# A change to a kernel

A Trainium2 kernel in Tile. Each change is traced through the code before it is run; then its result is given, and at the end why.

## The inputs

From the reference program:

~~~python
D_MODEL = 1024
BATCH = 1
SEQ = 512
DEPTH = 2
GRID_W = 64
CTX_LEN = 256
Q_BLOCK = 128
EPS = 1e-6
ROPE_BASE = 10000.0
H_A = 8
Q_LORA = 384
KV_LORA = 256
NOPE_A = 64
ROPE_A = 32
V_A = 64
H_B = 4
DH_B = 64
V_B = 2 * DH_B
D_FF = 2816
CONV_W = 3
QKV_B = H_B * 2 * DH_B
IN_W = Q_LORA + KV_LORA + ROPE_A + 3 * QKV_B + 2 * D_MODEL
N_EVEN = (DEPTH + 1) // 2
N_ODD = DEPTH // 2
POOL_WINDOWS = (2, 4, 8, 16)
POOL_GROUPS = 4
POOL_WIDTH = D_MODEL // 2
POOL_GDIM = POOL_WIDTH // POOL_GROUPS
SGU_GROUPS = 4
SGU_WIDTH = D_MODEL // 2
SGU_GDIM = SGU_WIDTH // SGU_GROUPS
SGU_CHUNK = 128
EVEN_IN = POOL_WIDTH + 2 * SGU_WIDTH
EVEN_MIX = POOL_WIDTH + SGU_WIDTH
NSA_HEADS = 8
NSA_KV_GROUPS = 2
NSA_HPG = NSA_HEADS // NSA_KV_GROUPS
NSA_HEAD_DIM = 64
NSA_WIDTH = NSA_HEADS * NSA_HEAD_DIM
NSA_KV_WIDTH = NSA_KV_GROUPS * NSA_HEAD_DIM
CMP_BLOCK = 32
CMP_STRIDE = 16
CMP_HIDDEN = 128
SEL_BLOCK = 64
SEL_TOPK = 16
WINDOW = 512
FORCE_SCORE = 1.0e4
ROPE_THETA = 500000.0
def setup_inputs(seed=0):
    out = dict(first_inputs(seed))
    for name, value in second_inputs(seed + 1).items():
        if name != "x":
            out[name + "_2"] = value
    return out
def setup_inputs(seed=0):
    import zlib
    import numpy as np
    out = dict(_drawn_inputs(seed))
    spreads = {}
    factors = {'g_mix': 8.0,
     'g_ffn': 3.745,
     'g_q': 8.0,
     'g_kv': 8.0,
     'lam_q1': 7.201,
     'lam_k1': 8.0,
     'lam_q2': 6.692,
     'lam_k2': 7.873,
     'g_sub': 8.0,
     'conv_b': 8.0,
     'ev_sgu_ln_b_2': 6.504,
     'od_cmp_k_pos_2': 8.0}
    for name, (base, spread) in spreads.items():
        noise = np.random.default_rng([zlib.crc32(name.encode()), seed]).standard_normal(out[name].shape)
        drawn = base * np.exp(spread * noise) if base else spread * noise
        out[name] = __import__('jax').numpy.asarray(drawn.astype(out[name].dtype))
    for name, factor in factors.items():
        out[name] = (out[name] * factor).astype(out[name].dtype)
    return out
~~~

## The kernel

This version passes the check below. Parts that the changes do not touch are left out, as marked.

~~~python
import contextlib
import itertools
import math
import numpy as np
import concourse.bass as bass
import concourse.tile as tile
from concourse import mybir
F32 = mybir.dt.float32
F32R = mybir.dt.float32r
I32 = mybir.dt.int32
BF16 = mybir.dt.bfloat16
AF = mybir.ActivationFunctionType
# ... lines 13 to 16 left out
D = 1024
KD = 8
T = 512
TC = 256
TJ = T + TC
L = 2
# ... lines 23 to 28 left out
COLS = {}
# ... lines 30 to 51 left out
def _units(w, ktiles, cols):
    a = w.reshape(-1, 128, w.shape[1])[ktiles][:, :, cols]
    return np.ascontiguousarray(a.transpose(1, 0, 2)).reshape(128, -1)
# ... lines 55 to 65 left out
        for m0 in range(0, KD, step):
            out.append(np.concatenate([_units(w, np.arange(k0, k0 + nk), np.arange(m * 128, m * 128 + 128))
                                       for m in range(m0, m0 + step)], axis=1))
    return out
def _rope_perm():
    r = np.arange(128)
    q, s, i = r // 32, (r % 32) // 16, r % 16
    return s * 64 + 16 * q + i
def _layout(inp):
    g = {k: np.asarray(v) for k, v in inp.items()}
    a = {}
    a["xT"] = np.ascontiguousarray(g["x"][0].T.reshape(KD, 128, T))
# ... lines 78 to 84 stand in the diff
        u = []
        o_ckv, o_kr, o_dq, o_dk, o_dv, o_ga, o_gb = 384, 640, 672, 1184, 1696, 2208, 3232
        ga, gb = _mtiles(w, np.arange(o_ga, o_gb)), _mtiles(w, np.arange(o_gb, o_gb + D))
        for m in range(KD):
            u += [ga[m], gb[m]]
        u += _wide(w, np.arange(o_dv, o_ga))
        dq, dk = _mtiles(w, np.arange(o_dq, o_dk)), _mtiles(w, np.arange(o_dk, o_dv))
        for h in range(H_B):
            u += [dq[h], dk[h]]
        u += _mtiles(w, np.arange(0, o_ckv)) + _mtiles(w, np.arange(o_ckv, o_kr))
        kr = np.arange(o_kr, o_dq)
        u += _mtiles(w, np.concatenate([np.arange(o_kr - 64, o_kr), kr, kr[_swap(32, 8)]]))
        w_in.append(np.stack(u))
        uq, ukv = g["w_uq"][l], g["w_ukv"][l]
        qu = []
        for p in range(4):
            parts = []
            for h in (2 * p, 2 * p + 1):
                b = h * 96
                r = np.arange(b + 64, b + 96)
                parts.append(_units(uq, np.arange(3), np.concatenate([np.arange(b, b + 96), r[_swap(32, 8)]])))
            kn = np.concatenate([np.arange(h * 128, h * 128 + 64) for h in (2 * p, 2 * p + 1)])
            parts.append(_units(ukv, np.arange(2), kn))
            qu.append(np.concatenate(parts, axis=1))
# ... lines 109 to 112 left out
        w_br.append(np.stack([np.concatenate([ba[m], bb[m]], axis=1) for m in range(KD)]))
# ... lines 114 to 117 left out
    for n, v in (("w_in", w_in), ("w_quk", w_quk), ("w_va", w_va), ("w_br", w_br), ("w_out", w_out),
                 ("w_up", w_up), ("w_down", w_down)):
        a[n] = np.stack(v)
    a["lam"] = np.ascontiguousarray(np.stack([g["lam_q1"], g["lam_q2"], g["lam_k1"], g["lam_k2"]], axis=1))
    w = g["ev_w_in_2"][0]
    a["ev_in"] = np.stack(_mtiles(w, np.arange(0, 1024)) + _wide(w, np.arange(1024, 1536)))
    a["ev_pool"] = np.ascontiguousarray(g["ev_pool_w_2"][0].transpose(1, 0, 2)).reshape(128, 512)
    a["sgu_wT"] = np.ascontiguousarray(g["ev_sgu_w_2"][0].transpose(2, 0, 1)).reshape(128, 512)
    a["sgu_bias"] = np.ascontiguousarray(g["ev_sgu_b_2"][0])
# ... lines 127 to 155 left out
    a["cmp_pos"] = np.ascontiguousarray(np.stack(
        [g[f"od_cmp_{n}_pos_2"][0].reshape(16, 128).T for n in ("k", "v")], axis=1)).reshape(128, 32)
    wo = g["od_w_out_2"][0]
    rows = np.concatenate([np.arange(h * 64, h * 64 + 64) for j in range(4) for h in (j, 4 + j)]
                          + [np.arange(512, 1024)])
    a["od_out"] = np.stack(_mtiles(wo[rows]))
    a["pos"] = np.ascontiguousarray(g["positions_2"].astype(np.int32))
    cols = np.zeros((128, NCOLS), np.float32)
    def put(name, v):
        c0, n = COLS[name]
        cols[:, c0:c0 + n] = v.reshape(n, 128).T
# ... lines 167 to 189 left out
def _constants():
    a = {}
    a["ident"] = np.eye(128, dtype=np.float32)
    t = np.arange(T)
    rows, colsp = (t // 64).astype(np.float32), (t % 64).astype(np.float32)
    def axial(dr):
        q = dr // 4
        f = (np.float32(10000.0) ** (-np.arange(q, dtype=np.float32) / np.float32(q))).astype(np.float32)
        ang = np.stack([(rows if d < 2 * q else colsp) * f[d % q] for d in range(dr)])
# ... lines 199 to 213 left out
    tq = np.arange(T).reshape(4, 128)
    ok = (n[None, None, :] * 16 + 31 <= tq[:, :, None]) & (n < 31)
    a["cmp_mask"] = np.where(ok, 0, -1.0e30).astype(np.float32).transpose(1, 0, 2).reshape(128, 128)
# ... lines 217 to 225 left out
    a["pool_inv"] = inv.reshape(128, 64)
    return a
class Build:
    def __init__(self, nc, tc, io, stop=None):
        self.nc, self.tc, self.io, self.stop = nc, tc, io, stop
    def col(self, name, j=0, n=1):
        c0, _ = COLS[name]
        return self.cols[:, c0 + j:c0 + j + n]
    def small(self, n=8):
        return self.sm.tile([128, n], F32, name="sm", tag=f"sm{n}", bufs=12)
    def weights(self, ap, n=1024, spare=False, pool=False, raw=None):
        nc = self.nc
        if raw is None:
            raw = self.wp.tile([128, 1024], F32, name="wraw", tag="raw", bufs=self.nw[0])
        nc.sync.dma_start(raw[:, :n], ap)
        if spare and self.joint:
            hi, lo = (self.p6.tile([128, 2 * TJ], F32R, name="wspare", tag="u6", bufs=self.n6) for _ in range(2))
        elif spare:
            hi, lo = (self.p4.tile([128, 2 * T], F32R, name="wspare", tag="u4", bufs=self.n4) for _ in range(2))
        else:
            hi = self.wp.tile([128, 1024], F32R, name="whi", tag="whi", bufs=self.nw[1])
            lo = self.wp.tile([128, 1024], F32R, name="wlo", tag="wlo", bufs=self.nw[1])
        with self.ahead_by(self.W["pri"][self.phase]):
            nc.scalar.activation(hi[:, :n], raw[:, :n], AF.Copy)
            (nc.gpsimd if pool else nc.vector).tensor_sub(lo[:, :n], raw[:, :n], hi[:, :n].bitcast(F32))
        return hi, lo
    def ahead_by(self, n):
        return self.tc.high_priority(offset=n) if n else contextlib.nullcontext()
    def split(self, dst, src, rows=slice(0, 128), c=slice(None), scale=None, srows=None):
# ... lines 255 to 263 left out
    def mm(self, out, w, x, wcols, xcols, first, last, wrows=slice(0, 128), xrows=slice(0, 128)):
# ... lines 265 to 295 left out
    def parts(self, u):
        return u[:, 0, :], u[:, 1, :]
    def psJ(self):
        return self.pp.tile([128, 1024], F32, name="psJ", tag="J", bufs=self.banks[0])
    def psM(self):
        return self.pp.tile([128, 512], F32, name="psM", tag="M", bufs=self.banks[1])
    @contextlib.contextmanager
    def psum(self, *banks):
        with self.tc.tile_pool(name="pp", bufs=1, space=PSUM) as pp:
# ... lines 305 to 324 left out
    def prods(self, units, K, cs, ks=range(KD), first=True, last=True):
        for i, k in enumerate(ks):
            x = self.parts(K[k])
            for pieces, w, w0 in units:
                wc = slice(w0 + k * 128, w0 + k * 128 + 128)
                for a, b in ((0, 0), (0, 1), (1, 0)):
                    for c in cs:
                        for ps, c0, c1 in pieces:
                            lo, hi = max(c.start, c0), min(c.stop, c1)
                            if lo < hi:
                                self.nc.tensor.matmul(ps[:, lo - c0:hi - c0], w[a][:, wc], x[b][:, lo:hi],
                                                      start=first and i == 0 and a == b,
                                                      stop=last and i == len(ks) - 1 and a == 1)
            yield
    @staticmethod
    def run_all(g):
        for _ in g:
            pass
    def beside(self, main, side):
        for _ in main:
            next(side, None)
        self.run_all(side)
    def first_units(self, src, banks):
        ahead, self.ahead = self.ahead, []
# ... lines 349 to 355 left out
    def finish(self, units, K, ks, segs, take, chain, pace, nxt=(), end=None):
        nxt = iter(nxt)
# ... lines 358 to 373 left out
    def square(self, st, x, c, last, scale=1.0):
# ... lines 375 to 381 left out
        first = c.start not in st["n"]
# ... lines 383 to 395 left out
    def spread(self, r, n):
        row = self.psM()
        self.rowcast(row, r, n)
        return row[:, :n * 128]
    def ada(self, l, order, conds, slot):
        nc = self.nc
        for i, j in enumerate(order):
            raw = slot()
# ... lines 404 to 407 left out
    def ada_block(self, l, j, cnd, raw, pool=False):
        nc = self.nc
        m = self.mod[cnd][l][:, j:j + 1]
        if pool:
            nc.gpsimd.tensor_mul(raw, raw, self.silu[cnd])
            nc.scalar.activation(raw, raw, AF.Copy, scale=0.5, accum_out=m)
        else:
            nc.vector.scalar_tensor_tensor(self.junk, raw, 0.5, self.silu[cnd], op0=ALU.mult, op1=ALU.mult, accum_out=m)
        nc.vector.tensor_add(m, m, self.col(f"b_ada{l}", j))
    def step(self, n=1):
        for _ in range(n):
# ... lines 419 to 424 left out
    def silus(self):
        new = lambda: self.p4.tile([128, 1024], F32, name="silu", tag="p4", bufs=self.n4)
        self.junk, self.silu = new(), [new(), new()]
        for cnd, s in enumerate(self.silu):
            for half in range(2):
                ps = self.psM()
                for k in range(4):
                    c = self.cc[:, 2, 2 * (4 * half + k) + cnd:2 * (4 * half + k) + cnd + 1]
                    self.nc.tensor.transpose(ps[:, k * 128:k * 128 + 128], c.to_broadcast([128, 128]), self.ident)
                self.nc.scalar.activation(s[:, half * T:half * T + T], ps, AF.Copy)
# ... lines 435 to 448 left out
    def lin(self, ps, w, H, n, nk=KD, w0=0, wm=128, rows=128):
# ... lines 450 to 458 left out
    def gates(self, l, H, n, pre, out, apart=0):
        nc = self.nc
        w = {}
        def fetch(i):
            if i < len(jobs):
                w[i] = self.weights(self.io["w_in"][l, jobs[i][0]])
        def part(i, j, pieces, get):
            t = self.t3()
            def done(c0, c1, ps):
                nc.scalar.activation(t[:, c0:c1], ps, AF.Tanh, scale=0.5)
                if len(out) == j:
                    out.append(self.dp.tile([128, TJ], F32, name="gate", tag="gate", bufs=2 * KD))
                if c1 == pieces[-1][1]:
                    nc.scalar.dma_start(out[j][:, pieces[0][0]:c1], t[:, pieces[0][0]:c1])
            if get is not None:
                done(0, T, get)
                yield
            else:
                fetch(i + 1)
                yield from self.project(w.pop(i), H, n, done, pieces=pieces)
        lat, ctx = (0, T), (T, TJ)
        lone = max(apart, len(pre))
# ... lines 481 to 506 left out
    def project(self, w, H, n, done, nk=KD, w0=0, pieces=((0, T), (T, TJ))):
# ... lines 508 to 569 left out
        for half, r in ((0, lo), (1, up)):
# ... lines 571 to 577 left out
        for half, r, o in ((0, lo, up), (1, up, lo)):
# ... lines 579 to 655 left out
    def b_norm(self, l, h, nq):
# ... lines 657 to 669 left out
        for c0, c1 in ((0, T), (T, TJ)):
            if c0 < nq:
                row = self.psM()
# ... lines 673 to 679 left out
    def a_inputs(self, l, H, nq):
        nc = self.nc
        raw, acc2 = [], self.t3()
# ... lines 683 to 707 left out
        row = self.psJ()
        self.rowcast(row, r, 6)
        ckv = []
        for m in range(2):
            nc.vector.scalar_tensor_tensor(raw[m], raw[m], self.col(f"g_kv{l}", m), row[:, :TJ], op0=ALU.mult,
                                           op1=ALU.mult)
            u = self.u6()
            self.split(u, raw[m])
            ckv.append(u)
        kb = [self.u6() for _ in range(4)]
        for k in kb:
            self.split(k, kr[64:96], rows=slice(64, 96))
# ... lines 720 to 722 left out
        ps = self.psM()
        self.colsum(ps, acc, nq // 128)
        rq = self.rsqrt(ps[:, :nq // 128], nq // 128, 1.0 / 384, EPS)
        qscale = self.small()
# ... lines 727 to 729 left out
    def a_cq(self, l, m, H, nq, cq, acc):
        nc = self.nc
        w = self.weights(self.io["w_in"][l, 28 + m])
        u, s = self.u6(), acc if m == 0 else self.t3()
        def done(c0, c1, ps):
            self.split(u, ps, c=slice(c0, c1), scale=self.col(f"g_q{l}", m))
# ... lines 736 to 740 left out
    def a_project(self, l, p, nq):
        nc, a = self.nc, self.a
        w = self.weights(self.io["w_quk"][l, p])
        def done(c0, c1, ps):
            for i in range(2):
                self.split(a["kb"][(2 * p + i) % 4], ps[i * 64:i * 64 + 64], rows=slice(0, 64), c=slice(c0, c1))
        yield from self.project(w, a["ckv"], TJ, done, nk=2, w0=768)
        for i in range(2):
            t, s, q = self.t3(), self.t3(), self.u6()
            def done(c0, c1, ps):
                if c0:
                    self.split(q, ps[:96], rows=slice(0, 96), c=slice(c0, c1))
# ... lines 753 to 756 left out
                self.split(q, t[:96, :T], rows=slice(0, 96), c=slice(0, T))
# ... lines 758 to 765 left out
    def a_scores(self, h, nq):
        nc, a = self.nc, self.a
        a["P"][h] = []
        for t in range(4):
            S = self.psJ()
            self.a_score(S, h, t * 128, self.LAT)
            c = self.small()
# ... lines 773 to 776 left out
            nc.scalar.activation(P, S[:, :TJ], AF.Exp, bias=c[:, 1:2], scale=qs, accum_out=c[:, 2:3])
# ... lines 778 to 781 left out
        if nq > T:
            S = self.psJ().rearrange("p (a b) -> p a b", a=2)
            for t in range(2):
                self.a_score(S[:, t], h, T + t * 128, self.CTX)
            c = self.small()
# ... lines 787 to 789 left out
            for t in range(2):
                nc.scalar.activation(P[:, t * TC:t * TC + TC], S[:, t, :TC], AF.Exp, bias=c[:, 2 + t:3 + t],
# ... lines 792 to 798 left out
    def a_values(self, h, V, nq):
# ... lines 800 to 806 left out
        def done(o, c0, c1):
            nc.scalar.activation(s[:64, c0:c1], o[64:128, :c1 - c0], AF.Copy)
            nc.vector.tensor_add(oa[r, c0:c1], o[0:64, :c1 - c0], s[:64, c0:c1])
        o = self.psM()
# ... lines 811 to 815 left out
        if nq > T:
            o = self.psM()
# ... lines 818 to 827 left out
    def weave(*gens):
        live = [[0, i, *g] for i, g in enumerate(gens)]
        got = [None] * len(gens)
        while live:
            x = min(live, key=lambda x: x[4][0] + (x[4][1] - x[4][0]) * (x[0] + 0.5) / x[3] if len(x) > 4 else (x[0] + 0.5) / x[3])
            try:
                next(x[2])
                x[0] += 1
            except StopIteration as e:
                got[x[1]] = e.value
                live.remove(x)
        return got
    @staticmethod
    def part(gen, n):
        yield from itertools.islice(gen, n)
    def attention(self, l, H, nq, gates, per):
        io, weave = self.io, self.weave
        self.phase = 1
        V = weave((self.values(lambda k2: self.weights(io["w_in"][l, 16 + k2]), KD, H, 1), 20))[0]
        self.b_setup(nq)
        weave((self.b_project(l, 0, H, nq), 34))
        W = self.W
        ns, nv = (11, 8) if nq > T else (9, 7)
        for h in range(H_B):
            todo = [(self.b_scores(l, h, nq), ns, W["bs"])]
            if h:
                todo.append((self.b_values(l, h - 1, V[h - 1], nq), nv, W["bv"]))
            if h > 1:
                todo.append((self.b_norm(l, h - 2, nq), 2, W["bn"]))
            if h + 1 < H_B:
                todo.append((self.b_project(l, h + 1, H, nq), 34 if nq > T else 26, W["bp"]))
            else:
                inputs = self.a_inputs(l, H, nq)
                n = 97 if nq > T else 73
                todo.append((self.part(inputs, W["ai"]), W["ai"], W["aw"]))
            todo.append((self.part(gates, per * W["g"][l][1 + h]), per * W["g"][l][1 + h], W["gw"]))
            weave(*[x for x in todo if x[1]])
        weave((self.b_values(l, H_B - 1, V[H_B - 1], nq), nv, W["bw"]), (inputs, n - W["ai"]),
              (self.b_norm(l, H_B - 2, nq), 2, W["bn"]))
        self.run_all(gates)
        self.phase = 2
        weave((self.a_project(l, 0, nq), 16), (self.b_norm(l, H_B - 1, nq), 2, W["bn"]))
        V = weave((self.values(lambda k2: self.weights(io["w_va"][l]), 2, self.a["ckv"], 2), 10))[0]
        ns, nv = (5, 8) if nq > T else (4, 8)
        for h in range(H_A):
            todo = [(self.a_scores(h, nq), ns, W["as"])]
            if h:
                todo.append((self.a_values(h - 1, V[(h - 1) // 2], nq), nv, W["av"]))
            if h % 2 == 1 and h + 1 < H_A:
                todo.append((self.a_project(l, (h + 1) // 2, nq), 16 if nq > T else 10, W["ap"]))
            weave(*todo)
        OB = [b["o"] for b in self.b]
        merge_b = weave((self.merge_b(l, OB, nq), 5), (self.a_values(H_A - 1, V[3], nq), nv))[0]
# ... lines 881 to 887 stand in the diff
            t = self.tt()
            self.nc.sync.dma_start(t[:, :n], d[:, :n])
            u = self.uu()
            self.split(u, t[:, :n], c=slice(0, n))
            out.append(u)
        return out
    def merge_b(self, l, OB, n):
        ob = self.fetch_heads(OB, n)
        w = [self.weights(self.io["w_br"][l, m]) for m in range(2)]
        if n > T:
            pb = [self.out(n) for _ in range(2)]
        else:
            j = self.psJ()
            pb = [[(j[:, i * T:i * T + T], 0, T)] for i in range(2)]
        yield
        yield from self.prods([(pb[i], w[i], 512) for i in range(2)], ob, [slice(0, n)], range(4))
        return ob, w, pb
    def merge(self, l, OA, G, n, ob, w2, pb2, xsrc, segs, chain, nxt):
        nc, io = self.nc, self.io
# ... lines 907 to 909 left out
        M = []
        def gated(m, pa, pb):
# ... lines 912 to 914 left out
            for g, pieces in ((gb, pb), (ga, pa)):
                for ps, c0, c1 in pieces:
                    nc.vector.scalar_tensor_tensor(g[:, c0:c1], g[:, c0:c1], 1.0, ps, op0=ALU.add, op1=ALU.mult)
# ... lines 918 to 921 left out
        pa2 = [self.out(n, True) for _ in range(2)]
        self.run_all(self.prods([(pa2[i], w2[i], 0) for i in range(2)], oa, full, range(4)))
        for m in range(2):
            gated(m, pa2[m], pb2[m])
        for m in range(2, KD):
            w = self.weights(io["w_br"][l, m])
            pa, pb = self.out(n, m % 2), self.out(n, m % 2)
            self.run_all(self.prods([(pb, w, 512)], ob, full, range(4)))
            self.run_all(self.prods([(pa, w, 0)], oa, full, range(4)))
            gated(m, pa, pb)
        X, st = [], self.stat()
        def take(m, ps, c, last):
            nc.vector.scalar_tensor_tensor(X[m][:, c], ps, self.mod[c.start >= T][l][:, 16 + m:17 + m], X[m][:, c],
                                           op0=ALU.mult, op1=ALU.add)
            self.square(st, X[m][:, c], c, last)
        def unit(m):
# ... lines 938 to 940 left out
            return self.weights(io["w_out"][l, m])
# ... lines 942 to 948 left out
        self.run_all(self.prods([(pieces[m], w[m], 0) for m in range(2)], M, full))
        for m in range(2):
            whole(m, pieces[m])
        for m in range(2, 5):
            w = unit(m)
            p = self.out(n, m % 2)
            self.run_all(self.prods([(p, w, 0)], M, full))
            whole(m, p)
        self.finish([(m, unit(m), 0) for m in range(5, KD)], M, range(KD), segs, take, chain(X, st), 4, nxt)
        return X
    def mod_chain(self, l, X, st, gain, sc, sh, H):
        nc = self.nc
        def chain(c):
            if not H:
                H.extend(self.uu() for _ in range(KD))
            mod = self.mod[c.start >= T][l]
            ps, n = self.sums(st, c)
            r = self.rsqrt(ps, n, 1.0 / D, EPS)
            a = self.small()
            nc.vector.scalar_tensor_tensor(a, mod[:, sc * 8:sc * 8 + 8], 1.0, self.col(f"{gain}{l}", 0, 8), op0=ALU.add,
# ... lines 969 to 971 left out
            row = self.spread(r, n)
            for m in range(KD):
                t, u = self.tt(), H[m]
                nc.vector.scalar_tensor_tensor(t[:, c], X[m][:, c], a[:, m:m + 1], row, op0=ALU.mult, op1=ALU.mult)
                shc = mod[:, sh * 8 + m:sh * 8 + m + 1]
                nc.scalar.activation(u[:, 0, c], t[:, c], AF.Identity, bias=shc)
                nc.vector.scalar_tensor_tensor(u[:, 1, c], t[:, c], shc, u[:, 0, c].bitcast(F32), op0=ALU.add,
                                               op1=ALU.subtract)
                yield
        return chain
    def conv_ffn(self, l, H, X, n, segs, segs2, take, chain, nxt, end=None):
        nc, io = self.nc, self.io
        full = [slice(0, n)]
        def conv(c, pieces):
            t = self.tt()
            for ps, c0, c1 in pieces:
                nc.scalar.activation(t[:, c0:c1], ps, AF.Identity, bias=self.col(f"conv_b{l}", c),
                                     scale=self.col(f"conv_w1{l}", c))
                nc.vector.scalar_tensor_tensor(t[:, c0 + 1:c1], ps[:, :-1], self.col(f"conv_w0{l}", c),
                                               t[:, c0 + 1:c1], op0=ALU.mult, op1=ALU.add)
                nc.vector.scalar_tensor_tensor(t[:, c0:c1 - 1], ps[:, 1:], self.col(f"conv_w2{l}", c),
                                               t[:, c0:c1 - 1], op0=ALU.mult, op1=ALU.add)
# ... lines 994 to 996 left out
        first = self.first_units([io["w_up"][l, i] for i in range(len(banks))], banks)
        self.start(first, H, segs)
        unit = 0
        for k0, nk in BLOCKS:
            hid = []
            for j in range(k0, k0 + nk):
                ts = []
                for half in range(2):
                    if first:
                        pieces = first.pop(0)[0]
                    else:
                        w = self.weights(io["w_up"][l, 2 * j + half])
                        self.step(2)
                        pieces = self.out(n, half)
                        self.run_all(self.prods([(pieces, w, 0)], H, full))
                    ts.append(conv(j + half * NFF, pieces))
# ... lines 1013 to 1015 left out
                nc.vector.scalar_tensor_tensor(s[:, :n], s[:, :n], 1.0, ta[:, :n], op0=ALU.add, op1=ALU.mult)
# ... lines 1017 to 1022 left out
            for m0 in range(0, 0 if tail else KD, step):
                w = self.weights(io["w_down"][l, unit])
                unit += 1
                for i0 in range(0, step, 2):
                    outs = [(self.out(n, i), w, (i0 + i) * nk * 128) for i in range(2)]
                    self.run_all(self.prods(outs, hid, full, range(nk)))
                    for i in range(2):
                        m = m0 + i0 + i
                        for ps, c0, c1 in outs[i][0]:
                            nc.vector.scalar_tensor_tensor(X[m][:, c0:c1], ps, self.mod[c0 >= T][l][:, 40 + m:41 + m],
                                                           X[m][:, c0:c1], op0=ALU.mult, op1=ALU.add)
        self.finish(self.halves(io["w_down"][l], unit), hid, range(4), segs2, take, chain, 2, nxt, end)
    def halves(self, src, unit):
        w = [self.weights(src[unit + i], spare=i == 3) for i in range(4)]
        return [(2 * i + h, w[i], 512 * h) for i in range(4) for h in range(2)]
    def lambdas(self):
        nc = self.nc
        self.nlam, self.gsub = [], []
        for l in range(L):
            t = self.t3()
            nc.sync.dma_start(t[:, :256], self.io["lam"][l:l + 1].rearrange("o a b -> o (a b)").to_broadcast([128, 256]))
            c = self.cp.tile([128, 8], F32, name=f"lam{l}")
            nc.vector.tensor_mul(t[:, 256:384], t[:, 0:128], t[:, 128:256])
            nc.vector.reduce_sum(c[:, 0:2], t[:, 256:384].rearrange("p (a b) -> p a b", a=2), axis=AX.X)
            nc.scalar.activation(c[:, 2:4], c[:, 0:2], AF.Exp)
            li = 0.8 - 0.6 * math.exp(-0.3 * l)
            nc.vector.tensor_sub(c[:, 4:5], c[:, 3:4], c[:, 2:3])
            nc.vector.tensor_scalar(c[:, 5:6], c[:, 4:5], -li, None, op0=ALU.add)
            nc.vector.tensor_scalar(c[:, 6:7], self.col(f"g_sub{l}"), 1.0 - li, None, op0=ALU.mult)
            self.nlam.append(c[:, 5:6])
            self.gsub.append(c[:, 6:7])
    def first_block(self):
        nc, tc, io = self.nc, self.tc, self.io
        self.phase = 0
        cc = self.cc = self.cp.tile([128, 3, 2 * KD], F32, name="ccol")
# ... lines 1058 to 1064 stand in the diff
        def raw6():
            return self.p6.tile([128, 2 * TJ], F32, name="araw", tag="u6", bufs=self.n6)[:, :1024]
# ... lines 1067 to 1083 stand in the diff
                        nc.tensor.matmul(ps[:4, c], parts[:, k].rearrange("p a c -> p (a c)"), w[a][:, c],
                                         start=k + a == 0, stop=k + a == KD)
# ... lines 1086 to 1148 stand in the diff
            if l == 0:
                pass
            else:
                xs = []
                for m in range(KD):
                    d = self.dp.tile([128, T], F32, name="xs", tag="xs", bufs=KD)
                    nc.gpsimd.dma_start(d, X[m][:, :T])
                    xs.append(d)
                pre = self.first_units([io["w_in"][l, i] for i in range(3)], [[(self.psM(), 0, T)] for _ in range(3)])
                self.start(pre, H, [lat])
            G, done, per = [], self.W["g"][l][0], 16 if n > T else 8
# ... lines 1160 to 1166 stand in the diff
                gates = self.gates(l, H, n, pre, G)
                done = 3 + (done - 3) * 8
            self.weave((self.part(gates, done), done), (self.side_steps(), 33))
            if l == 0:
                for name in ("rope_bc", "rope_bs", "rope_a"):
                    nc.sync.dma_start(getattr(self, name), io[name])
                self.lambdas()
            OA, OB, merge_b = self.attention(l, H, n, gates, per)
            if l == L - 1:
                self.second_pools()
                merge_b = self.fetch_heads(OB, n), *merge_b[1:]
            def xsrc(m, x):
                if l == 0:
                    nc.sync.dma_start(x[:, :T], io["xT"][m])
                    nc.sync.dma_start(x[:, T:], io["ctxT"][m])
# ... lines 1182 to 1184 left out
            def norm(X, st):
                return self.mod_chain(l, X, st, "g_ffn", 4, 3, H)
            segs = [ctx, lat] if l == 0 else [A, B]
            X = self.merge(l, OA, G, n, *merge_b, xsrc, segs, norm, [io["w_up"][l, i] for i in range((1, 3)[l])])
            if l == 0:
                self.silus()
                self.side = itertools.chain(self.ada(1, sixths(1, 0), (0, 1), raw),
                                            self.ada(1, sixths(2, 4, 3, 5), (0,), raw))
                st = self.stat()
                Hn = []
                def take(m, ps, c, last):
                    nc.vector.scalar_tensor_tensor(X[m][:, c], ps, self.mod[c.start >= T][l][:, 40 + m:41 + m],
                                                   X[m][:, c], op0=ALU.mult, op1=ALU.add)
                    self.square(st, X[m][:, c], c, last)
                self.conv_ffn(l, H, X, n, segs, [lat, ctx], take, self.mod_chain(1, X, st, "g_mix", 1, 0, Hn),
                              [io["w_in"][1, i] for i in range(2)])
# ... lines 1201 to 1204 left out
            else:
                S = self.entry(X)
                def take(m, ps, c, last):
                    nc.vector.scalar_tensor_tensor(X[m][:, c], ps, self.mod[0][l][:, 40 + m:41 + m],
                                                   X[m][:, c], op0=ALU.mult, op1=ALU.add)
# ... lines 1210 to 1220 left out
        return self.pp.tile([128, T], F32, name="ps", tag="ps", bufs=8)
    def state(self):
        return {"H": [self.u4() for _ in range(KD)], "row": self.t2(),
                "rc": self.sm.tile([128, 4], F32, name="rc", tag="rc", bufs=2)}
    def entry(self, X):
        nc = self.nc
        S, st, st2 = self.state(), self.stat(), self.stat()
        H, rc = S["H"], S["rc"]
        def take(m, c, last):
            self.split(H[m], X[m][:, c], c=c, scale=self.g_entry[:, m:m + 1])
            self.square(st, X[m][:, c], c, last)
            self.square(st2, X[m][:, c], c, last, scale=self.col("g_final", m))
        def chain(c):
            ps, n = self.sums(st, c)
            r = self.rsqrt(ps, n, 1.0 / D, EPS)
            ps, n = self.sums(st2, c)
            v, r2 = self.small(), self.small()
            nc.vector.tensor_mul(v[:, :n], r, r)
            nc.vector.tensor_mul(v[:, :n], v[:, :n], ps)
            self.rsqrt(v[:, :n], n, 1.0 / D, EPS, r2[:, :n])
# ... lines 1241 to 1244 left out
            nc.scalar.activation(S["row"][:, c], self.spread(rc[:, t0:t0 + n], n), AF.Copy)
            row = self.spread(r, n)
            for m in range(KD):
                nc.vector.scalar_tensor_tensor(X[m][:, c], X[m][:, c], self.col("g_final", m), row, op0=ALU.mult,
# ... lines 1249 to 1252 left out
    def border(self, X, M, st, post, pre):
        nc = self.nc
        S = self.state() if pre else {}
        stx = self.stat() if pre else None
        def chain(c):
            ps, n = self.sums(st, c)
            r = self.rsqrt(ps, n, 1.0 / D, EPS)
            yield
            yield
            row = self.spread(r, n)
            for m in range(KD):
                nc.vector.scalar_tensor_tensor(M[m][:, c], M[m][:, c], self.col(post, m), row, op0=ALU.mult, op1=ALU.mult)
                nc.vector.tensor_add(X[m][:, c], X[m][:, c], M[m][:, c])
                if pre:
                    self.split(S["H"][m], X[m][:, c], c=c, scale=self.col(pre, m))
# ... lines 1268 to 1271 left out
        def end():
            ps, n = self.sums(stx, slice(0, T))
            self.rsqrt(ps, n, 1.0 / D, EPS, S["rc"][:, :n])
            yield
            yield
            nc.scalar.activation(S["row"], self.spread(S["rc"], n), AF.Copy)
        S["chain"], S["end"] = chain, end if pre else None
# ... lines 1279 to 1281 left out
    def unit2(self, w, K, w0=0, nk=KD, ps=None):
        ps = self.bank() if ps is None else ps
        self.run_all(self.prods([([(ps, 0, T)], w, w0)], K, self.ALL, range(nk)))
        return ps
    def wide2(self, get, H, n, outs, per=2):
        for k in range(KD):
            if k % per == 0:
                w = get(k // per)
            x = self.parts(H[k])
# ... lines 1291 to 1294 left out
    def out_proj(self, name, Y, X, post, pre, nxt, order=range(KD), first=None):
        nc = self.nc
        self.phase = 10
        M, st = {}, self.stat()
        def take(m, ps, c, last):
            if m not in M:
                M[m] = self.t2()
            nc.scalar.activation(M[m][:, c], ps, AF.Copy)
# ... lines 1303 to 1306 left out
        fresh = first is None
        first = first or [(self.bank(), self.weights(self.io[name][m])) for m in range(3)]
        w = {3: self.weights(self.io[name][3], spare=True)}
        self.run_all(self.prods([([(ps, 0, T)], w, 0) for ps, w in first], Y, self.ALL, order, fresh))
        for m in range(4, KD):
            w[m] = self.weights(self.io[name][m], spare=m == KD - 1)
        for m in range(3):
            whole(m, first[m][0])
        whole(3, self.unit2(w[3], Y))
        S = self.border(X, M, st, post, pre)
        self.finish([(m, w[m], 0) for m in range(4, KD)], Y, range(KD), self.HALVES, take, S["chain"], 3, nxt, S["end"])
        return S
    def gelu2(self, t, src):
# ... lines 1320 to 1325 left out
        nc.vector.scalar_tensor_tensor(s, s, 1 / 0.044715, src, op0=ALU.add, op1=ALU.mult)
        nc.scalar.activation(s, s, AF.Tanh, scale=0.044715 * c)
        nc.vector.scalar_tensor_tensor(t, s, 1.0, src, op0=ALU.add, op1=ALU.mult)
    def swiglu(self, l, S, X, post, pre, nxt, beside=iter(())):
        nc, io = self.nc, self.io
        H, row = S["H"], S["row"]
        self.phase = 6
        M, st = [self.t2() for _ in range(KD)], self.stat()
        first = self.first_units([io["ffn_gu"][l, i] for i in range(5)], self.banks5())
# ... lines 1335 to 1371 left out
    def even_mixer(self, S, X, post, pre, nxt):
        nc, io = self.nc, self.io
        H, row, rc = S["H"], S["row"], S["rc"]
        self.phase = 7
        first = self.first_units([io["ev_in"][i] for i in range(5)], self.banks5())
        self.start(first, H, self.HALVES)
        consts = self.p4.tile([128, 2, T], F32, name="sgu", tag="u4", bufs=self.n4)
        bias, wraw = consts[:, 0], consts[:, 1]
# ... lines 1380 to 1385 left out
        for pieces, _, _ in first:
# ... lines 1387 to 1444 left out
        for k, _ in enumerate(self.wide2(lambda k: self.weights(io["ev_in"][8 + k]), H, 512, pv)):
# ... lines 1446 to 1526 left out
        nc, io = self.nc, self.io
# ... lines 1528 to 1543 left out
        for half in range(2):
# ... lines 1545 to 1549 left out
        for half in range(2):
# ... lines 1551 to 1567 left out
    def nsa_keys(self, t):
        nc = self.nc
        K = [self.u4() for _ in range(2)]
# ... lines 1571 to 1577 left out
    def nsa_inputs(self, S, q0):
        nc, io = self.nc, self.io
        H, row, rc = S["H"], S["row"], S["rc"]
# ... lines 1581 to 1601 left out
        yield from self.wide2(vv, H, 280, pv, per=3)
# ... lines 1603 to 1606 left out
        for t in range(4):
            sc = rc[:, t:t + 1]
# ... lines 1609 to 1626 left out
        nc, io = self.nc, self.io
# ... lines 1628 to 1722 left out
        tiles = [(br, kt, min(kt * 128, 256)) for br in range(2) for kt in range(4)]
# ... lines 1724 to 1752 left out
        H, rc = S["H"], S["rc"]
# ... lines 1754 to 1762 left out
    def ret_project(self, h, S):
        nc, io = self.nc, self.io
        H, row = S["H"], S["row"]
# ... lines 1766 to 1779 left out
    def ret_attend(self, h, done):
        nc, io = self.nc, self.io
# ... lines 1782 to 1805 left out
        of = self.t2()
        nc.scalar.activation(of, o, AF.Copy)
        mean = self.psM()
        nc.tensor.matmul(mean, self.avg, of, start=True, stop=True)
# ... lines 1810 to 1818 left out
        row = self.spread(r, 4)
# ... lines 1820 to 1823 left out
    def odd_mixer(self, S, X, post, pre, nxt):
        nc, io, weave = self.nc, self.io, self.weave
        H, row = S["H"], S["row"]
        self.phase = 8
        first = self.first_units([io["od_in"][i] for i in range(5)], self.banks5())
        self.start(first, H, self.HALVES)
        first = [x[0][0][0] for x in first]
# ... lines 1831 to 1864 left out
        W = self.W
# ... lines 1866 to 1884 left out
        X = [self.t2() for _ in range(KD)]
        K = [None] * KD
        def fetch(i):
            t = self.t2()
            nc.sync.dma_start(t, spilled[i])
            K[i] = self.u4()
            self.split(K[i], t, scale=0.5 if i >= 4 else None)
# ... lines 1892 to 1895 left out
        weave((self.prods([([(ps, 0, T)], w, 0) for ps, w in units], K, self.ALL, (4, 5, 6, 7, 0, 1, 2), True, False), 7),
              (self.nsa_values(order[-1], keep), 10))
# ... lines 1898 to 1903 left out
        nc, io = self.nc, self.io
# ... lines 1905 to 1910 left out
        X, S = self.odd_mixer(S, X, "ln_mix_post1", "ln_ffn_pre1", [io["ffn_gu"][1, i] for i in range(3)])
# ... lines 1912 to 1916 left out
        nc, tc, io = self.nc, self.tc, self.io
# ... lines 1918 to 1935 left out
    def consts(self):
        nc, io = self.nc, self.io
# ... lines 1938 to 1942 left out
        self.ident = load("ident", [128, 128])
# ... lines 1944 to 1948 left out
        self.mod = [[self.cp.tile([128, 48], F32, name=f"mod{c}{l}") for l in range(L)] for c in range(2)]
        self.g_entry = self.cp.tile([128, 8], F32, name="g_entry")
        nc.vector.tensor_mul(self.g_entry, self.col("g_final", 0, 8), self.col("ln_mix_pre0", 0, 8))
    def run(self):
        nc, tc, io = self.nc, self.tc, self.io
        with tc.tile_pool(name="cp", bufs=1) as cp, tc.tile_pool(name="sm", bufs=1) as sm, \
                tc.tile_pool(name="dp", bufs=1, space=DRAM) as dp, \
                tc.tile_pool(name="wp", bufs=1) as wp:
# ... lines 1957 to 1980 left out
    io, feed = {}, {}
    for name, a in arrays.items():
        feed[f"in_{name}_dram"] = a
        io[name] = nc.dram_tensor(f"in_{name}_dram", list(a.shape), mybir.dt.from_np(a.dtype), kind="ExternalInput").ap()
# ... lines 1985 to 1990 left out
~~~

## The check

Each version is built for the chip and then run in the instruction-level simulator with its race detector on. The run must end, and the outputs must be finite and agree with the reference within bounds. A version can fail by a data race, a semaphore race, a deadlock, NaN or inf, wrong values, a read of memory that it has not written, or a refusal by the build. The simulator fills memory that was never written with NaN and refuses most reads of bytes that still belong to an earlier tile. Tile gives a tile its slot at its first write; tiles of one tag take their slots in the order in which the code first writes them, while other ready work may be reordered; a deadlock over slots is found when the kernel is built.

## Change 1, to the kernel above

~~~diff
--- before.py
+++ after.py
@@ -78,7 +78,8 @@
     a["ctxT"] = np.ascontiguousarray(g["ctx"][0].T.reshape(KD, 128, TC))
     a["ccol"] = np.ascontiguousarray(np.stack([g["c"][0], g["c_ctx"]]).reshape(2, KD, 128).transpose(2, 1, 0)).reshape(128, 2 * KD)
     a["w_ada"] = np.ascontiguousarray(g["w_ada"].transpose(0, 2, 1).reshape(L, 48, 128, D))
-    a["w_sh"] = np.ascontiguousarray(g["w_ada"][0][:, :D].reshape(KD, 128, D))
+    w = g["w_ada"][0][:, :2 * D].reshape(KD, 128, 2, 2, T)
+    a["w_mod"] = np.ascontiguousarray(w.transpose(3, 0, 1, 2, 4)).reshape(2, KD, 128, 2 * T)
     w_in, w_quk, w_va, w_br, w_out, w_up, w_down = [], [], [], [], [], [], []
     for l in range(L):
         w = g["w_in"][l]
@@ -881,7 +882,7 @@
         return self.a["o"], OB, merge_b
     W = {"bs": (0, 0.9), "bv": (0.1, 0.8), "bp": (0.1, 0.9), "bn": (0.1, 0.6), "g": ((16, 0, 0, 0, 0), (3, 4, 3, 3, 3)), "gw": (0, 1), "ap0": 6, "ada": 0, "ai": 60, "aw": (0.2, 1), "bw": (0.1, 1), "as": (0, 0.8),
          "av": (0.1, 1), "ap": (0, 0.8), "rp": (27, 14, 13, 14, 13, 14, 13, 0, 0), "ra": (8, 5, 8, 5, 8, 5, 8, 5),
-         "bl": (0.3, 1), "lag": 4, "sc": (), "sf": 6, "nxt": 2, "pri": (0, 0, 0, 0, 0, 0, 0, 0, 120, 0, 0), "ns": (0, 0.8), "nv": (0.1, 1), "raw": (0, 1), "rpw": (0, 1)}
+         "bl": (0.3, 1), "lag": 4, "mp": (), "nxt": 2, "pri": (0, 0, 0, 0, 0, 0, 0, 0, 120, 0, 0), "ns": (0, 0.8), "nv": (0.1, 1), "raw": (0, 1), "rpw": (0, 1)}
     def fetch_heads(self, src, n):
         out = []
         for d in src:
@@ -1058,7 +1059,6 @@
         nc.sync.dma_start(cc[:, 0], io["ccol"])
         nc.scalar.activation(cc[:, 1], cc[:, 0], AF.Tanh, scale=0.5)
         nc.vector.scalar_tensor_tensor(cc[:, 2], cc[:, 1], 1.0, cc[:, 0], op0=ALU.add, op1=ALU.mult)
-        self.silus()
         X = [self.t3() for _ in range(KD)]
         def raw():
             return self.wp.tile([128, 1024], F32, name="araw", tag="raw", bufs=self.nw[0])
@@ -1067,17 +1067,17 @@
         def sixths(*which):
             return [s * 8 + j for s in which for j in range(8)]
         H = [self.u6() for _ in range(KD)]
-        shift = self.sm.tile([128, KD, 2], F32, name="shift", tag="shift", bufs=1)
-        raws, norm, pre = {}, {}, []
+        mods = self.cp.tile([128, 2, KD, 2], F32, name="mods")
+        parts = self.cp.tile([128, KD, 2, 2], F32R, name="cparts")
+        c2 = cc[:, 2].rearrange("p (k c) -> p k c", c=2)
+        nc.scalar.activation(parts[:, :, 0], c2, AF.Copy)
+        nc.vector.tensor_sub(parts[:, :, 1], c2, parts[:, :, 0].bitcast(F32))
+        norm, pre = {}, []
         W = self.W
-        def shifts():
+        def modulation(half):
             ps = self.psJ()
-            parts = self.cp.tile([128, KD, 2, 2], F32R, name="cparts")
-            c2 = cc[:, 2].rearrange("p (k c) -> p k c", c=2)
-            nc.scalar.activation(parts[:, :, 0], c2, AF.Copy)
-            nc.vector.tensor_sub(parts[:, :, 1], c2, parts[:, :, 0].bitcast(F32))
             for k in range(KD):
-                w = self.weights(io["w_sh"][k], raw=raw6())
+                w = self.weights(io["w_mod"][half, k], raw=raw6(), pool=(half, k) in W["mp"])
                 for a in range(2):
                     for i in range(2):
                         c = slice(i * T, i * T + T)
@@ -1086,63 +1086,55 @@
             rows = self.p4.tile([128, 1024], F32, name="rows", tag="p4", bufs=self.n4)
             nc.scalar.activation(rows[:4], ps[:4], AF.Copy)
             col = self.psM()
-            for m in range(KD):
-                nc.tensor.transpose(col[:, 4 * m:4 * m + 4], rows[:4, m * 128:m * 128 + 128], self.ident[:4, :4])
-            v = col[:, :32].rearrange("p (m a c) -> p m a c", a=2, c=2)
-            b = self.col("b_ada0", 0, 8).unsqueeze(2).to_broadcast([128, 8, 2])
-            nc.vector.scalar_tensor_tensor(shift, v[:, :, 0], 0.5, b, op0=ALU.mult, op1=ALU.add)
-            nc.vector.scalar_tensor_tensor(shift, v[:, :, 1], 0.5, shift, op0=ALU.mult, op1=ALU.add)
-        def fetch(i):
-            if i < 2 * KD:
-                raws[i] = raw6()
-                nc.sync.dma_start(raws[i], io["w_ada"][0, 8 + i % KD])
-        def first(i):
-            cnd, m = divmod(i, KD)
-            self.ada_block(0, 8 + m, cnd, raws[i], cnd == 0 and m in W["sc"])
+            for j in range(8):
+                nc.tensor.transpose(col[:, 4 * j:4 * j + 4], rows[:4, j * 128:j * 128 + 128], self.ident[:4, :4])
+            v = col[:, :32].rearrange("p (s m a c) -> p s m a c", s=2, m=4, a=2)
+            ms = slice(half * 4, half * 4 + 4)
+            out = mods[:, :, ms]
+            b = self.col("b_ada0", 0, 16).rearrange("p (s m) -> p s m", s=2)[:, :, ms]
+            g = self.col("g_mix0", 0, 8)[:, ms].unsqueeze(2).to_broadcast([128, 4, 2])
+            for i in range(2):
+                nc.vector.scalar_tensor_tensor(out[:, i], v[:, i, :, 0], 0.5, b[:, i].unsqueeze(2).to_broadcast([128, 4, 2]),
+                                               op0=ALU.mult, op1=ALU.add)
+            nc.vector.scalar_tensor_tensor(out, v[:, :, :, 1], 0.5, out, op0=ALU.mult, op1=ALU.add)
+            nc.vector.scalar_tensor_tensor(out[:, 1], out[:, 1], 1.0, g, op0=ALU.add, op1=ALU.mult)
         def stats(cnd):
             c = (slice(0, T), slice(T, TJ))[cnd]
             n = c.stop - c.start
             r = self.rstd_cols(X, c, n)
             row = self.psM()
             self.rowcast(row, r, n // 128)
-            norm[cnd] = c, n, row, self.small()
+            norm[cnd] = c, n, row
         def second(i):
             cnd, m = divmod(i, KD)
-            c, n, row, a = norm[cnd]
+            c, n, row = norm[cnd]
             u, t = H[m], self.t3()
-            nc.vector.scalar_tensor_tensor(a[:, m:m + 1], self.mod[cnd][0][:, 8 + m:9 + m], 1.0,
-                                           self.col("g_mix0", m), op0=ALU.add, op1=ALU.mult)
-            nc.vector.scalar_tensor_tensor(t[:, :n], X[m][:, c], a[:, m:m + 1], row[:, :n], op0=ALU.mult, op1=ALU.mult)
-            shc = shift[:, m, cnd:cnd + 1]
-            nc.scalar.activation(u[:, 0, c], t[:, :n], AF.Identity, bias=shc)
-            nc.vector.scalar_tensor_tensor(u[:, 1, c], t[:, :n], shc, u[:, 0, c].bitcast(F32),
-                                           op0=ALU.add, op1=ALU.subtract)
-        def lead(i0):
-            for i in range(i0, i0 + KD):
-                first(i)
-                if i == 3:
-                    for k in range(KD):
-                        nc.sync.dma_start(X[k][:, T:], io["ctxT"][k])
-                fetch(i + W["sf"])
-                if i == 7:
-                    stats(1)
-                if i > i0:
-                    second(i - 1)
-                    yield
-            second(i0 + KD - 1)
-            yield
+            sh, a = (mods[:, i, m, cnd:cnd + 1] for i in range(2))
+            nc.vector.scalar_tensor_tensor(t[:, :n], X[m][:, c], a, row[:, :n], op0=ALU.mult, op1=ALU.mult)
+            nc.scalar.activation(u[:, 0, c], t[:, :n], AF.Identity, bias=sh)
+            nc.vector.scalar_tensor_tensor(u[:, 1, c], t[:, :n], sh, u[:, 0, c].bitcast(F32), op0=ALU.add,
+                                           op1=ALU.subtract)
+        def lead(cnd):
+            for m in range(KD):
+                second(cnd * KD + m)
+                if cnd == 0 and m == 3:
+                    modulation(1)
+                yield
+            if cnd == 0:
+                stats(1)
+                self.silus()
         for m in range(KD):
             nc.sync.dma_start(X[m][:, :T], io["xT"][m])
         stats(0)
-        shifts()
-        for i in range(W["sf"]):
-            fetch(i)
-            if 0 < i < 4:
-                pre.append(([(self.psM(), 0, T)], self.weights(io["w_in"][0, i - 1], pool=True), 0))
+        modulation(0)
+        j = self.psJ()
+        for i in range(3):
+            pre.append(([(j[:, i * T:i * T + T] if i < 2 else self.psM(), 0, T)], self.weights(io["w_in"][0, i], spare=i < 2, pool=True), 0))
+        for k in range(KD):
+            nc.sync.dma_start(X[k][:, T:], io["ctxT"][k])
         ahead = lead(0)
         next(ahead)
-        for _ in self.prods(pre, H, [slice(0, T)]):
-            next(ahead, None)
+        self.beside(self.prods(pre, H, [slice(0, T)]), ahead)
         lat, ctx, A, B = slice(0, T), slice(T, TJ), slice(0, TC), slice(TC, T)
         for l in range(L):
             n = TJ if l == 0 else T
@@ -1160,7 +1152,7 @@
             if l == 0:
                 gates = self.gates(l, H, n, pre, G, self.W["ap0"])
                 lone = self.W["ap0"] - 3
-                self.weave((self.part(gates, 3 + 8 * lone), 8 * lone), (lead(KD), 8))
+                self.weave((self.part(gates, 3 + 8 * lone), 8 * lone), (lead(1), 8))
                 done = done * 16 + 3 + lone - 3 - 16 * lone
                 self.side = self.ada(0, sixths(2, 4, 3, 5), (0, 1), raw6)
             else:
~~~

### Trace

1. The diff, hunk by hunk.
 - `_layout`: `w_sh` is replaced by `w_mod`, shape (2, KD, 128, 1024).
 - `W`: keys `sc`, `sf` go and `mp` = () comes.
 - Start of `first_block`: the early `self.silus()` is gone (tag `p4`, `psM`).
 - Tiles: `shift` (pool `sm`) is gone, `mods` [128,2,8,2] comes in `cp`, and `cparts` is written before its use in the helper.
 - `shifts` becomes `modulation(half)`: one `psJ`, one `rows`, one `col`, eight `raw6` per call.
 - `fetch` and `first` are removed, `second` reads `mods`, and `lead(cnd)` now calls `modulation(1)`, `stats(1)` and `silus`.
 - `pre`: two units lie in one `psJ` and take `spare` weights (tag `u6`); the third takes a `psM`.
 - The weave calls `lead(1)`.

2. Layout of `w_mod`. The first 2048 columns are reshaped to (k, 128, s, half, 512) and transposed by (3,0,1,2,4) to (half, k, 128, s, 512). Row k of a half therefore holds columns s*512 + c, with c the column inside that half. Half 0, s=0 is shift columns 0..511, and s=1 is scale columns 1024..1535. `io["w_mod"][half, k]` is [128,1024], as `weights` expects. Transpose j reads columns j*128, so j = 4*s + m, and `"p (s m a c)"` with s=2, m=4, a=2 matches 32 columns. The four rows are (a c) from `parts[:, k]`. The layout closes.

3. Arithmetic. `w[0]` and `w[1]` are both multiplied by the four rows of hi and lo. `start=k + a == 0` fires only at the first pair and `stop=k + a == KD` at k=7, a=1, once for each of the two banks. Then out = 0.5*v(a=0) + b, plus 0.5*v(a=1). The 0.5 belongs to `cc[:, 2]` = (tanh+1)*x. Bias columns 0..7 are shift and 8..15 scale, as `mod_chain(..., 1, 0, ...)` also orders them. The last operation gives (1+scale)*g on `out[:, 1]`, and `second` takes i=0 as `sh` and i=1 as `a`. Values agree with the removed formula.

4. Are the new VectorE operands legal? `v[:, :, :, 1]` is [128,2,4,2] with steps 16, 4, 1; `out` is the same shape with steps 16, 2, 1. That is three dimensions after the partition. The Trainium skill describes an operand as a start address and step/count pairs with the channel count apart, but the layout of three 3-D patterns that it names has no immediate, so it does not show that three free dimensions fit here. Each instruction has one PSUM input, fp32, and its output is in SBUF. The broadcasts have step 0 on the last dimension. This likely closes, with residual doubt about the builder.

5. Who writes `mods` before each read? `modulation(0)` writes m 0..3, called before `lead(0)`. `next(ahead)` runs `second(0)`. In `beside`, after prods k=0 comes `second(1)`, after k=1 `second(2)`, and after k=2 `second(3)` and then `modulation(1)`. After k=3 comes `second(4)`, which reads m=4, written by then. After k=6 comes `second(7)`. After k=7 the generator runs its rest, `stats(1)` and `silus()`. Every prods step k reads `H[k]` after `second(k)`: k=0 after `next(ahead)`, k=4 after the fourth trip, k=7 after the seventh. This closes.

6. PSUM slots, tag J. `merge_b` holds two `self.out(n)` while `merge` holds two `self.out(n, True)`, each of 768 columns. The definition of `out` is left out, but eight banks in all allow no other split than J=2 and M=4 if `True` means two M tiles. J demand here is `modulation(0)`'s `ps`, freed by the copy to `rows`; then `j`, first written at k=0; then `modulation(1)`'s `ps` while `j` is open. That is two slots. `modulation(1)` needs no data from the `pre` sums, and its `ps` takes the slot that `j` does not hold, so tag `J` closes no cycle. The halves of `j` are 512 fp32 each, exactly one bank, so each `start` clears only its own bank's bits.

7. PSUM slots, tag M. Open at `lead(0)` are `row` of `stats(0)` and the third `pre` tile. `col` of `modulation(1)` is a third and is freed by its readers. `stats(1)` comes after `second(7)`, so the first `row` is already finished with. Later, `row` of `stats(1)` and the third `pre` tile stay open, and `silus` takes four tiles in turn, each freed by a ScalarE copy. Two free slots suffice. The removed order held three `pre` tiles and a row, so pressure falls.

8. Tag `u6`. Is there a cycle? First writes run: eight raws, four `wspare`, `H[0..3]`, eight raws, `H[4..7]`. The `wspare` tiles are held until k=7. The most that must be live is 8+4 and one raw, 13. `n6` is left out. In `a_inputs` the projections read all 8 tiles of `H` while 2 `ckv`, 4 `kb` and the `cq` tiles (three for 384 columns) exist, 17 in all if the left-out lines keep that order. The 13 fit beneath it. Each raw waits for nothing but its own split.

9. Which branch does `spare` take? `if spare and self.joint` is set in left-out lines. Under joint the tile is [128, 1536], and `hi[:, :n]` with n=1024 is inside it; `prods` reads columns up to 1023. Layer 0 is where the u6 tiles of width TJ are in use. Nothing printed contradicts this.

10. Tags `whi`/`wlo`. The earlier order held three pairs for `pre`, so at least three slots exist. Now one pair is held while `modulation(1)` rotates through the other two. `j` used as a name in `first_block` does not meet the local `j` of `modulation` or the comprehension in `sixths`. This closes.

11. Does moving `silus()` leave a reader without `self.silu`? Its readers are in `ada_block`. The first such reader left is `self.side = self.ada(0, ...)`, consumed in the weave, after `beside` has run `lead(0)` to its end. Tag `p4` sees rows, rows, two silus, then `junk` at its first write: three live at once, where the removed order had two silus with `rows` and then with `junk`. `rows` is freed by the transposes. This closes.

12. Are the unwritten `self.mod[cnd][0][:, 8:16]` read later? Layer 0's `mod_chain` takes sc=4, sh=3; `merge` takes 16+m and `conv_ffn` 40+m. The side computes groups 2, 4, 3, 5. No printed line reads columns 0..15 of layer 0. The removed `first`, `fetch`, `raws` and `shift` have no other printed user.

13. The context half. `X[k][:, T:]` is loaded before `lead(0)`, and `stats(1)` reads it later. `lead(1)` gives m 0..7 with cnd=1 and yields eight times, matching the 8 in the weave. `mods[:, i, m, 1:2]` is complete by then. The lone gate pieces read columns 0..T while `lead(1)` writes T..TJ, so they are disjoint. `done(0, T, get)` takes a slice of `j` as it took a tile, though the line that unpacks `pre` is left out.

14. Weighing. No step reached a fault. The riskiest new access is `second(4)` reading `mods` written by `modulation(1)` in mid-generator; it closes with `if cnd == 0 and m == 3` standing before that read. The four `wspare` slots in `u6` are the next risk and rest on a count of slots used later. The forecast is that the version passes.

Verdict before the run: it passes the check (chance of passing: 84 in 100).

### Result

The version passed the check.

## Why change 1 passed

A near version deadlocked:

~~~text
DeadlockException: Deadlock detected!
Tile whi_628 (needed by I-630, InstActivation from kernel.py::250) is waiting for a slot of tag 'whi' (without tag= or offset=, a tile's tag is its name) of pool 'wp' (bufs=3); all of that tag's slots are held by whi_283, whi_558, whi_581.
Tile psM_421 (needed by I-422, InstMatmult from kernel.py::1090) is waiting for a slot of tag 'M' of pool 'pp' (bufs=4); all of that tag's slots are held by psM_165, psM_266, psM_273, psM_280.
Tile wraw_748 (needed by I-749, InstDMACopy from kernel.py::241) is waiting for a slot of tag 'raw' of pool 'wp' (bufs=3); all of that tag's slots are held by wraw_626, wraw_669, wraw_712.
[cut]
~~~

From that version to this one:

~~~diff
--- before.py
+++ after.py
@@ -1128,6 +1128,7 @@
         stats(0)
         modulation(0)
+        j = self.psJ()
         for i in range(3):
-            pre.append(([(self.psM(), 0, T)], self.weights(io["w_in"][0, i], spare=i < 2, pool=True), 0))
+            pre.append(([(j[:, i * T:i * T + T] if i < 2 else self.psM(), 0, T)], self.weights(io["w_in"][0, i], spare=i < 2, pool=True), 0))
         for k in range(KD):
             nc.sync.dma_start(X[k][:, T:], io["ctxT"][k])
~~~

The place where the near version broke is PSUM tag `M`, with four slots (`bufs=4` in the message). `lead(0)` calls `modulation(1)` after `second(3)`. By then `row` of `stats(0)` is open, because `second(4)` to `second(7)` still read it. The `pre` sums are open until their product with `H[7]`. `modulation(1)` then needs one more `M` tile, `col`.

In the near version all three `pre` sums were `self.psM()`. Its message shows tag `M` full with `psM_165`, `psM_266`, `psM_273` and `psM_280`, likely `row` and the three sums, while `psM_421`, needed by `I-422` at the line of the transpose into `col`, waits. The cycle follows: `second(4)` needs `mods` from `col`, `row` and the sums are released only after the later `second` calls, and `col` needs one of their slots.

Here `j[:, i * T:i * T + T] if i < 2 else self.psM()` puts two sums in one `psJ`. `M` then holds `row`, one sum and `col`, three of four. `J` holds `j` and the `ps` of `modulation(1)`, two. Each half of `j` is 512 fp32, one 2 KiB bank, so by the PSUM page the `start` of one sum does not clear the bits of the other.

The rule comes from the code and the message: a tile asked for in mid-generator must find a slot not held by work that waits for it.

On a chip. No chip run of this version is shown, and a pass in the simulator leaves that open.

The trace in hindsight. The forecast was right. Step 7 decided it by counting `row`, one sum and `col`; step 6 did the same for `J`. Step 8 is false in "The most that must be live is 8+4 and one raw, 13": all raws are first written before `H[4]`, so the need is 9 during `modulation(1)` (four `H`, four `wspare`, one raw) and 12 afterwards. Step 4 is false in "Each instruction has one PSUM input": the last one, on `out[:, 1]` and `g`, has none, which is legal as well. Step 14 ranked the read of `mods` highest, while the near run broke on the `M` slots. Step 6's split rested on the left-out `out`; the message confirms four `M` slots, which leave four banks, and the pass needs two `J` slots. The message also gives three `whi` slots, as step 10 inferred. Steps 8 and 9 leaned on the unseen `n6` and `joint`.

To carry over. When a helper that takes a PSUM tile is moved into a generator that runs beside open accumulations, count the slots of its tag held at that point, and check whether any holder waits for the helper's result.
